# A change to a kernel

A Trainium2 kernel in raw Bass. Each change is traced through the code before it is run; then its result is given, and at the end why.

## The inputs

From the reference program:

~~~python
D_MODEL = 1024
BATCH = 1
SEQ = 2048
DEPTH = 2
BLOCK = 128
MLA_HEADS = 6
MLA_Q_RANK = 192
MLA_KV_RANK = 128
MLA_NOPE = 64
MLA_ROPE = 32
MLA_V = 64
DIFF_HEADS = 4
DIFF_QK = 32
DIFF_V = 64
SWA_HEADS = 6
SWA_KV_HEADS = 2
SWA_DIM = 64
WINDOW = 128
W_MLA = MLA_HEADS * MLA_V
W_DIFF = DIFF_HEADS * DIFF_V
W_SWA = SWA_HEADS * SWA_DIM
D_MIX = W_MLA + W_DIFF + W_SWA
IN_SIZES = (MLA_Q_RANK, MLA_KV_RANK, MLA_ROPE,
            DIFF_HEADS * 2 * DIFF_QK, DIFF_HEADS * 2 * DIFF_QK, W_DIFF,
            W_SWA, SWA_KV_HEADS * SWA_DIM, SWA_KV_HEADS * SWA_DIM,
            D_MIX)
D_IN = sum(IN_SIZES)
REL_BUCKETS = 32
REL_MAX_DIST = 128
BIAS_HEADS = DIFF_HEADS + SWA_HEADS
ROPE_THETA = 10000.0
DEEPNORM_ALPHA = (2 * DEPTH) ** 0.25
DEEPNORM_BETA = (8 * DEPTH) ** -0.25
kernel_name = "hymba_style_mla_diff_swa_encoder"
_drawn_inputs = setup_inputs
def setup_inputs(seed: int = 0) -> dict:
    key = jax.random.key(seed)
    ks = jax.random.split(key, 14)
    f32 = jnp.float32
    nrm = lambda k, shape, sc: jax.random.normal(k, shape, f32) * sc
    return {
        "x": nrm(ks[0], (BATCH, SEQ, D_MODEL), 1.0),
        "w_in": nrm(ks[1], (DEPTH, D_MODEL, D_IN), D_MODEL ** -0.5),
        "mla_q_norm": 1.0 + nrm(ks[2], (DEPTH, MLA_Q_RANK), 0.02),
        "mla_kv_norm": 1.0 + nrm(ks[3], (DEPTH, MLA_KV_RANK), 0.02),
        "mla_w_uq": nrm(ks[4], (DEPTH, MLA_Q_RANK, MLA_HEADS * (MLA_NOPE + MLA_ROPE)), MLA_Q_RANK ** -0.5),
        "mla_w_ukv": nrm(ks[5], (DEPTH, MLA_KV_RANK, MLA_HEADS * (MLA_NOPE + MLA_V)), MLA_KV_RANK ** -0.5),
        "diff_lambda": nrm(ks[6], (DEPTH, 4, DIFF_QK), 0.1),
        "diff_subln": 1.0 + nrm(ks[7], (DEPTH, DIFF_V), 0.02),
        "swa_sink": nrm(ks[8], (DEPTH, SWA_HEADS), 0.5),
        "rel_bias": nrm(ks[9], (REL_BUCKETS, BIAS_HEADS), 0.3),
        "w_out": nrm(ks[10], (DEPTH, D_MIX, D_MODEL), DEEPNORM_BETA * D_MIX ** -0.5),
        "ln_g": 1.0 + nrm(ks[11], (DEPTH, D_MODEL), 0.02),
        "ln_b": nrm(ks[12], (DEPTH, D_MODEL), 0.02),
    }
def setup_inputs(seed=0):
    import zlib
    import numpy as np
    out = dict(_drawn_inputs(seed))
    spreads = {}
    factors = {'mla_q_norm': 8.0,
     'mla_kv_norm': 8.0,
     'mla_w_uq': 3.834,
     'mla_w_ukv': 3.647,
     'diff_lambda': 8.0,
     'diff_subln': 8.0,
     'swa_sink': 64.0,
     'rel_bias': 4.791}
    for name, (base, spread) in spreads.items():
        noise = np.random.default_rng([zlib.crc32(name.encode()), seed]).standard_normal(out[name].shape)
        drawn = base * np.exp(spread * noise) if base else spread * noise
        out[name] = __import__('jax').numpy.asarray(drawn.astype(out[name].dtype))
    for name, factor in factors.items():
        out[name] = (out[name] * factor).astype(out[name].dtype)
    return out
~~~

## The kernel

This version passes the check below. Parts that the changes do not touch are left out, as marked.

~~~python
import math
from contextlib import ExitStack
import numpy as np
import concourse.bass as bass
from concourse import mybir
ALU = mybir.AluOpType
ACT = mybir.ActivationFunctionType
F32 = mybir.dt.float32
F32R = mybir.dt.float32r
AX = mybir.AxisListType
ds = bass.ds
DEPTH = 2
SEQ = 2048
D = 1024
P = 128
KD = D // P
NB = SEQ // P
CH = 512
NCH = SEQ // CH
MLA_HEADS, Q_RANK, KV_RANK, NOPE, ROPE, DV = 6, 192, 128, 64, 32, 64
DIFF_HEADS, DIFF_QK = 4, 32
SWA_HEADS, SWA_KV, SWA_DIM, WINDOW = 6, 2, 64, 128
GRP = SWA_HEADS // SWA_KV
D_MIX = (MLA_HEADS + DIFF_HEADS + SWA_HEADS) * DV
REL_BUCKETS, REL_MAX_DIST = 32, 128
BIAS_HEADS = DIFF_HEADS + SWA_HEADS
ALPHA = float((2 * DEPTH) ** 0.25)
MLA_SCALE = 1.0 / math.sqrt(NOPE + ROPE)
# ... lines 29 to 32 left out
N_RAW, N_SPLIT = 14, 8
N_TILES = N_RAW + N_SPLIT
V_HEADS = MLA_HEADS + DIFF_HEADS + SWA_KV
REL_W = 4 * P - 1
def lam_init(layer):
    return 0.8 - 0.6 * math.exp(-0.3 * layer)
def build(nc, x, w_in, q_norm, kv_norm, w_uq, w_uk, w_uv, lam_vecs, subln, sink, rel_bias,
          w_out, ln_g, ln_b, c_ident, c_rope, c_onehot, c_window, c_sides, c_blocks, c_rows,
          c_pairs, out):
    dram = lambda name, shape: nc.dram_tensor(name, shape, F32).ap()
    skew_d = dram("skew_d", (BIAS_HEADS, P * REL_W))
    band_d = dram("band_d", (BIAS_HEADS, 2, P, 3 * P))
    band_f_d = dram("band_f_d", (SWA_HEADS, P, 3 * P))
    side_d = dram("side_d", (DIFF_HEADS, 32, SEQ))
    block_d = dram("block_d", (32, SEQ))
    raw_d = dram("raw_d", (N_RAW, P, SEQ))
    split_d = dram("split_d", (2, N_SPLIT * P, SEQ))
    mq_d = dram("mq_d", (MLA_HEADS, 2, NOPE + ROPE, SEQ))
    mk_d = dram("mk_d", (MLA_HEADS, 2, NOPE, SEQ))
    kr_d = dram("kr_d", (2, ROPE, SEQ))
    v_d = dram("v_d", (V_HEADS, P, NB, DV))
    o_d = dram("o_d", (D_MIX, SEQ))
    x1_d = dram("x1_d", (SEQ, D))
    with ExitStack() as top:
        ident = top.enter_context(nc.sbuf_tensor("ident", [P, P], F32))
        ident_r = top.enter_context(nc.sbuf_tensor("ident_r", [P, P], F32R))
        ones = top.enter_context(nc.sbuf_tensor("ones", [P, P], F32))
        psum = top.enter_context(nc.psum_tensor("psum", [P, 8, 512], F32))
        shared = (nc, top, ident, ident_r, ones, psum)
        bias_tables(shared, rel_bias, c_ident, c_onehot, c_window, c_sides, c_blocks, c_rows,
                    skew_d, band_d, band_f_d, side_d, block_d)
        for layer in range(DEPTH):
            src = x if layer == 0 else x1_d
            dst = out if layer == DEPTH - 1 else x1_d
# ... lines 67 to 74 stand in the diff
            output_projection(shared, layer, src, raw_d, o_d, subln, w_out, ln_g, ln_b, c_pairs, dst)
def stage(shared, name):
    nc = shared[0]
    ctx = ExitStack()
    used = []
    def sem(n):
        used.append(nc.alloc_semaphore(f"{name}_{n}"))
        return used[-1]
    def clear():
        nc.clear_and_free_semaphores(used)
        nc.all_engine_barrier()
    ctx.callback(clear)
    sb = lambda n, shape, dt=F32: ctx.enter_context(nc.sbuf_tensor(f"{name}_{n}", shape, dt))
    two = lambda n: [sem(f"{n}{b}") for b in range(2)]
    return ctx, sb, sem, two
def bias_tables(shared, rel_bias, c_ident, c_onehot, c_window, c_sides, c_blocks, c_rows,
                skew_d, band_d, band_f_d, side_d, block_d):
    nc, top, ident, ident_r, ones, psum = shared
    ctx, sb, sem, two = stage(shared, "tab")
    with ctx:
        onehot = sb("onehot", [REL_BUCKETS, REL_W])
        table = sb("table", [REL_BUCKETS, BIAS_HEADS])
        spread = sb("spread", [REL_BUCKETS, BIAS_HEADS, P])
        by_rel = sb("by_rel", [P, BIAS_HEADS, REL_W])
        tiles = sb("tiles", [P, BIAS_HEADS, 3 * P])
        tiles_hi = sb("tiles_hi", [P, BIAS_HEADS, 3 * P], F32R)
        tiles_lo = sb("tiles_lo", [P, BIAS_HEADS, 3 * P], F32R)
        window = sb("window", [P, 3 * P])
        sides = sb("sides", [32, 2, SEQ])
        rows = sb("rows", [32, 2])
        far = sb("far", [32, 2, BIAS_HEADS])
        acc = sb("acc", [32, SEQ])
        acc_hi = sb("acc_hi", [32, SEQ], F32R)
        side = sb("side", [32, DIFF_HEADS, SEQ], F32R)
        blocks = sb("blocks", [32, SEQ])
        blocks_r = sb("blocks_r", [32, SEQ], F32R)
        loaded, spread_ready, rel_psum, rel_ready, skewed, toeplitz = (
            sem(n) for n in ("loaded", "spread_ready", "rel_psum", "rel_ready", "skewed", "toeplitz"))
        masked, tiles_ready, side_ready, stored, chain, ones_set = (
            sem(n) for n in ("masked", "tiles_ready", "side_ready", "stored", "chain", "ones_set"))
        scales = [1.0 / DIFF_SCALE] * DIFF_HEADS + [1.0 / SWA_SCALE] * SWA_HEADS
        with nc.Block() as block:
            @block.sync
            def _(sp):
                for dst, src in ((ident[:, :], c_ident), (onehot[:, :], c_onehot), (table[:, :], rel_bias),
                                 (window[:, :], c_window), (sides[:, :, :], c_sides),
                                 (blocks[:, :], c_blocks), (rows[:, :], c_rows)):
                    sp.dma_start(dst, src).then_inc(loaded, 16)
                for n, bucket in enumerate((REL_BUCKETS // 2 - 1, REL_BUCKETS - 1)):
# ... lines 124 to 136 left out
                sp.dma_start(band_d[:, 0].rearrange("h p n -> p h n"), tiles_hi[:, :, :].bitcast(F32)
                             ).then_inc(stored, 16)
                sp.dma_start(band_d[:, 1].rearrange("h p n -> p h n"), tiles_lo[:, :, :].bitcast(F32)
                             ).then_inc(stored, 16)
                sp.wait_ge(side_ready, DIFF_HEADS + 1)
                sp.dma_start(side_d.rearrange("h r n -> r h n"), side[:, :, :].bitcast(F32)).then_inc(stored, 16)
                sp.dma_start(block_d, blocks_r[:, :].bitcast(F32)).then_inc(stored, 16)
                sp.wait_ge(stored, 80)
            @block.gpsimd
            def _(pool):
                nc.gpsimd.memset(ones[:, :], 1.0).then_inc(ones_set, 1)
            @block.tensor
            def _(pe):
                pe.wait_ge(spread_ready, 1)
                for h in range(BIAS_HEADS):
                    if h >= 8:
                        pe.wait_ge(rel_ready, h - 7)
                    nc.tensor.matmul(psum[:, h % 8, 0:REL_W], spread[:, h, :], onehot[:, :],
                                     start=True, stop=True).then_inc(rel_psum, 1)
            @block.scalar
            def _(act):
                for h in range(BIAS_HEADS):
                    act.wait_ge(rel_psum, h + 1)
                    nc.scalar.activation(by_rel[:, h, :], psum[:, h % 8, 0:REL_W], ACT.Copy,
                                         scale=scales[h]).then_inc(rel_ready, 1)
            @block.vector
            def _(dve):
                dve.wait_ge(loaded, 16 * 9)
                dve.wait_ge(ones_set, 1)
                for h in range(BIAS_HEADS):
                    last = nc.vector.tensor_scalar(spread[:, h, :], ones[0:REL_BUCKETS, :], table[:, h:h + 1],
                                                   None, ALU.mult)
                last.then_inc(spread_ready, 1)
                nc.vector.tensor_copy(ident_r[:, :], ident[:, :])
                nc.vector.tensor_copy(blocks_r[:, :], blocks[:, :]).then_inc(side_ready, 1)
                n = 0
                for h in range(DIFF_HEADS):
# ... lines 174 to 176 left out
                    nc.vector.scalar_tensor_tensor(acc[:, :], sides[:, 1, :], far[:, 1, h:h + 1], acc[:, :],
                                                   ALU.mult, ALU.add).then_inc(chain, 1)
                    dve.wait_ge(chain, n + 2)
                    nc.vector.tensor_copy(acc_hi[:, :], acc[:, :]).then_inc(chain, 1)
                    dve.wait_ge(chain, n + 3)
                    nc.vector.tensor_scalar(acc[:, :], acc[:, :], rows[:, 0:1], None, ALU.mult).then_inc(chain, 1)
                    dve.wait_ge(chain, n + 4)
                    nc.vector.scalar_tensor_tensor(side[:, h, :], acc_hi[:, :], rows[:, 1:2], acc[:, :],
                                                   ALU.mult, ALU.add).then_inc(side_ready, 1)
# ... lines 186 to 188 left out
                for h in range(DIFF_HEADS, BIAS_HEADS):
                    last = nc.vector.tensor_tensor(tiles[:, h, :], tiles[:, h, :], window[:, :], ALU.add)
                last.then_inc(masked, 1)
# ... lines 192 to 196 left out
def input_projection(shared, layer, x, w_in, raw_d, split_d):
    nc, top, ident, ident_r, ones, psum = shared
    ctx, sb, sem, two = stage(shared, f"in{layer}")
    with ctx:
# ... lines 201 to 210 left out
        hi_stored, lo_stored = sem("hi_stored"), sem("lo_stored")
        x_turned, x_hi_ready, x_lo_ready = sem("x_turned"), sem("x_hi_ready"), sem("x_lo_ready")
        w_hi_ready, w_lo_ready, h_psum = sem("w_hi_ready"), sem("w_lo_ready"), sem("h_psum")
        act_out, dve_out = sem("act_out"), sem("dve_out")
        w_tiles = w_in[layer]
        half = SEQ // 2
# ... lines 217 to 221 left out
        with nc.Block() as block:
            @block.sync
            def _(sp):
# ... lines 225 to 270 left out
            def _(pool):
                pool.sem_inc(h_psum, 2)
                with pool.Fori(0, N_TILES // 2) as i:
                    for b in range(2):
                        pool.wait_ge(w_loaded[b], i * 16 + 16)
                        pool.wait_ge(h_psum, i * 2 + (b + 1))
                        nc.gpsimd.tensor_tensor(w_hi[:, b], w_raw[:, b], ones[:, :].unsqueeze(1).broadcast_to(
                            [P, KD, P]), ALU.mult).then_inc(w_hi_ready, 1)
                        pool.wait_ge(w_hi_ready, i * 2 + (b + 1))
                        nc.gpsimd.tensor_tensor(w_lo[:, b], w_raw[:, b], w_hi[:, b], ALU.subtract
                                                ).then_inc(w_lo_ready, 1)
# ... lines 282 to 364 left out
def latent_projection(shared, layer, raw_d, q_norm, kv_norm, w_uq, w_uk, w_uv, c_rope,
                      mq_d, mk_d, kr_d, v_d):
    nc, top, ident, ident_r, ones, psum = shared
    ctx, sb, sem, two = stage(shared, f"lat{layer}")
    QW = MLA_HEADS * (NOPE + 2 * ROPE)
    RANK_B = Q_RANK - P
# ... lines 371 to 374 left out
    JOBS = [("kr", None, slice(2 * ROPE, 3 * ROPE))] + [("nope", t, slice(0, P)) for t in range(3)]
    JOBS += [("rot", None, slice(0, P)), ("rot", None, slice(0, 2 * ROPE))] + [("key", 6 + t, slice(0, P)) for t in range(3)]
    DVE_OPS = ["kr_a", "kr_b", "lo0", "lo1", "lo2", "lo3", "a0", "b0", "a1", "b1", "lo4", "lo5", "lo6", "lo7", "lo8"]
    after = {name: n + 1 for n, name in enumerate(DVE_OPS)}
    freed = ["lo1", "lo2", "lo3", "a0", "b0", "b1", "lo6", "lo7", "lo8"]
    with ctx:
# ... lines 381 to 428 left out
        with nc.Block() as block:
# ... lines 430 to 464 left out
            def _(pool):
# ... lines 466 to 492 left out
            def _(pe):
                def turn_values(t):
                    pe.wait_ge(vt_loaded, 16 * (t + 1))
                    for q in range(4):
# ... lines 497 to 499 left out
                        for b in range(4):
                            last = nc.tensor.transpose(psum[:, n % 2, b * P:(b + 1) * P],
                                                       vt[:, (4 * q + b) * P:(4 * q + b + 1) * P], ident[:, :])
                        last.then_inc(v_psum, 1)
                turn_values(0)
                pe.wait_ge(sq_ready, 2)
                for b in range(NB):
                    at = slice(b * P, (b + 1) * P)
                    nc.tensor.matmul(psum[:, 2, b:b + 1], squares[:, 0, at], ones[:, 0:1], start=True, stop=False)
                    last = nc.tensor.matmul(psum[:, 2, b:b + 1], squares[0:RANK_B, 1, at], ones[0:RANK_B, 0:1],
                                            start=False, stop=True)
                last.then_inc(sums, 1)
                pe.wait_ge(sq_ready, 3)
                for b in range(NB):
                    last = nc.tensor.matmul(psum[:, 3, b:b + 1], squares[:, 0, b * P:(b + 1) * P], ones[:, 0:1],
                                            start=True, stop=True)
                last.then_inc(sums, 1)
                turn_values(1)
                turn_values(2)
                for n in range(2 * NB // 4):
# ... lines 520 to 522 left out
                    last = nc.tensor.matmul(psum[:, 4 + n % 4, :], ones[:, :],
                                            diag[:, n % 2].rearrange("p a n -> p (a n)"), start=True, stop=True)
                    last.then_inc(spread, 1)
                for t, (col, kind) in enumerate(TILES):
# ... lines 527 to 529 left out
                    if kind == "q":
                        pe.wait_ge(wq_ready, 4)
                        w_h, w_l, blocks = wq_hi, wq_lo, ((0, 0, P), (1, 1, RANK_B))
                    else:
                        pe.wait_ge(wk_ready, 2)
                        w_h, w_l, blocks = wk_hi, wk_lo, ((2, 0, P),)
# ... lines 536 to 540 left out
                    for n, (w, x_, (b, wb, rows)) in enumerate(terms):
                        for k in range(NCH):
                            last = nc.tensor.matmul(psum[:, 4 * (t % 2) + k, :], w[0:rows, wb, col:col + P],
                                                    x_[0:rows, b, k * CH:(k + 1) * CH],
                                                    start=(n == 0), stop=(n == len(terms) - 1))
                    last.then_inc(proj, 1)
                for b in range(NB):
                    pe.wait_ge(dve_done, after["lo7"]) if b < 4 else pe.wait_ge(v_out, 4 * N_VT + b - 3)
                    at = slice(b * P, (b + 1) * P)
                    for n, (x_, w) in enumerate(((hi, wk_hi), (lo, wk_hi), (hi, wk_lo))):
                        last = nc.tensor.matmul(psum[:, 4 + b % 4, 0:MLA_HEADS * DV], x_[:, 2, at], w[:, 1, :],
                                                start=(n == 0), stop=(n == 2))
                    last.then_inc(v_psum, 1)
            @block.scalar
            def _(act):
                def copy_values(t):
                    if t >= 1:
                        act.wait_ge(v_stored, 16 * t)
                    for q in range(4):
                        n = 4 * t + q
                        act.wait_ge(v_psum, n + 1)
                        nc.scalar.activation(v_turned[:, :, 4 * q:4 * q + 4, :], psum[:, n % 2, :].rearrange(
                            "p (b h d) -> p h b d", b=4, d=DV), ACT.Copy).then_inc(v_out, 1)
# ... lines 564 to 571 left out
                for n in range(3):
                    act.wait_ge(normed, n + 1)
                    nc.scalar.activation(hi[c_rows[n], n, :], c[c_rows[n], n, :], ACT.Copy).then_inc(hi_ready, 1)
                rot_n = 0
                for j, (kind, tile, rows) in enumerate(JOBS):
                    if j >= 2:
                        act.wait_ge(out_stored[j % 2], stored_after[j - 1][j % 2])
                    if tile is None:
                        rot_n += 1
                        act.wait_ge(rotated, rot_n)
                        src = (rot_a if rot_n != 3 else rot2_a)[rows]
                    else:
                        act.wait_ge(proj, tile + 1)
                        src = flat(tile, rows)
                    nc.scalar.activation(out_hi[rows, j % 2, :], src, ACT.Copy).then_inc(act_hi, 1)
                for b in range(NB):
                    n = 4 * N_VT + b
                    act.wait_ge(v_psum, n + 1)
                    nc.scalar.activation(v_mla[:, :, b, :], psum[:, 4 + b % 4, 0:MLA_HEADS * DV].rearrange(
                        "p (h d) -> p h d", d=DV), ACT.Copy).then_inc(v_out, 1)
            @block.vector
            def _(dve):
                for n, (rank, over) in enumerate(NORMS):
                    dve.wait_ge(sums, n + 1)
                    nc.vector.tensor_scalar(means[:, n * NB:(n + 1) * NB], psum[:, 2 + n, 0:NB], over, 1e-6,
                                            ALU.mult, ALU.add).then_inc(means_ready, 1)
                dve.wait_ge(inv_ready, 1)
                def diags(first):
                    for n in range(first, first + NB):
                        if n >= 8 and n % 4 == 0:
                            dve.wait_ge(spread, n // 4 - 1)
                        nc.vector.tensor_scalar(diag[:, n // 4 % 2, n % 4, :], ident[:, :], inv[:, n:n + 1], None,
                                                ALU.mult).then_inc(diag_ready, 1)
                def apply(n):
                    nc.vector.scalar_tensor_tensor(c[c_rows[n], n, :], psum[c_rows[n], 4:8, :].rearrange(
                        "p a n -> p (a n)"), gains[c_rows[n], n:n + 1], c[c_rows[n], n, :], ALU.mult, ALU.mult
# ... lines 608 to 610 left out
                    nc.vector.tensor_tensor(lo[c_rows[n], n, :], c[c_rows[n], n, :], hi[c_rows[n], n, :],
                                            ALU.subtract).then_inc(lo_ready, 1)
                diags(0)
                dve.wait_ge(spread, NB // 4)
                apply(0)
                apply(1)
                diags(NB)
                split(0)
                split(1)
                dve.wait_ge(spread, 2 * NB // 4)
                apply(2)
                kr = JOBS[0][2]
                partner = slice(kr.stop, kr.stop + ROPE)
                nc.vector.tensor_tensor(rot_a[kr], c[kr, 1, :], cos[kr, :], ALU.mult).then_inc(dve_done, 1)
                nc.vector.tensor_tensor(rot_b[kr], c[partner, 1, :], sin[partner, :], ALU.mult).then_inc(dve_done, 1)
                split(2)
                def job_lo(j):
                    kind, tile, rows = JOBS[j]
                    dve.wait_ge(act_hi, j + 1)
                    src = flat(tile, rows) if tile is not None else (rot2_a if j == 5 else rot_a)[rows]
                    nc.vector.tensor_tensor(out_lo[rows, j % 2, :], src, out_hi[rows, j % 2, :], ALU.subtract
                                            ).then_inc(dve_done, 1)
                for j in range(4):
                    job_lo(j)
                dve.wait_ge(proj, R1 + 1)
                nc.vector.tensor_tensor(rot_a[:, :], flat(R1), cos[:, :], ALU.mult).then_inc(dve_done, 1)
                dve.wait_ge(proj, S1 + 1)
                nc.vector.tensor_tensor(rot_b[:, :], flat(S1), sin[:, :], ALU.mult).then_inc(dve_done, 1)
                dve.wait_ge(proj, RS2 + 1)
                low, high = JOBS[5][2], slice(2 * ROPE, P)
                dve.wait_ge(v_stored, 16 * N_VT)
                nc.vector.tensor_tensor(rot2_a[low], flat(RS2, low), cos[low, :], ALU.mult).then_inc(dve_done, 1)
# ... lines 643 to 648 stand in the diff
    ctx, sb, sem, two = stage(shared, f"{kind}{layer}")
    mla = kind == "mla"
    M = 1 if mla else 2
    HEADS = MLA_HEADS if mla else DIFF_HEADS
    K = NOPE + ROPE if mla else P
    OPS = 2
    SLOTS = 2 if mla else 3
    TURN0, N_TURN = 2 * SLOTS, 6 // SLOTS - 1
    PV0, N_PV = TURN0 + N_TURN, 8 - TURN0 - N_TURN
    DEEP = 2 if mla else 4
    SCALE = MLA_SCALE if mla else DIFF_SCALE
    V0 = 0 if mla else MLA_HEADS
    STEPS = 2 * NB
    GROUPS = STEPS // 2
    PAIRS = HEADS // 2
    HALF = SEQ // 2
    HALVES = 2 * M * STEPS
    CHUNKS = 4 // N_TURN
    DRAIN = 4
    with ctx:
        q_op = sb("q_op", [K, 2, OPS, SEQ], F32R)
        k_op = sb("k_op", [K, 2, OPS, SEQ], F32R)
        v_op = sb("v_op", [P, 2, NB, DV])
        probs = sb("probs", [P, DEEP, SEQ])
        turned = sb("turned", [P, 2, NB, 2 * P])
        o_head = sb("o_head", [DV, 2, SEQ])
        odd = sb("odd", [DV, 2, 2 * P])
        total = sb("total", [DV, 2, 2 * P])
        diag = sb("diag", [P, 2, 2, P])
        row_max = sb("row_max", [P, 2, M, 2])
        shift = sb("shift", [P, 2, M])
        row_sum = sb("row_sum", [P, 2, M, 2])
        sums = sb("sums", [P, 2, 4])
        loaded, v_loaded, o_stored = two("loaded"), two("v_loaded"), two("o_stored")
        scored, maxed, shifted, exped, summed, inverted, diag_ready = (
            sem(n) for n in ("scored", "maxed", "shifted", "exped", "summed", "inverted", "diag_ready"))
        turn_done, copied, pv_done, odd_out, total_out, o_ready = (
            two("turn_done"), two("copied"), sem("pv_done"), sem("odd_out"), sem("total_out"), sem("o_ready"))
        if not mla:
# ... lines 688 to 692 left out
            lam_loaded, lam_chain, dots_ready, dots_exp, ratio_ready, mixed = (
                sem(n) for n in ("lam_loaded", "lam_chain", "dots_ready", "dots_exp", "ratio_ready", "mixed"))
        LOADS = 16 * (6 if mla else 18)
        def slot_of(n, m, half):
            at = 2 * (M * (n % STEPS) + m) + half
# ... lines 698 to 700 left out
        def banks(n, m, half):
            slot, _ = slot_of(n, m, half)
            return psum[:, 2 * slot:2 * slot + 2, :]
        def exp_target(n, m):
            return probs[:, n % DEEP, :] if m == 0 else probs1[:, n % 2, :]
        def done_by(first, n, lag):
            return n - lag < STEPS and (n >= lag or not first)
        def group_at(first, n, lag):
            return (n - lag) // 2 if (n - lag) % 2 == 0 and done_by(first, n, lag) else None
        with nc.Block() as block:
            @block.sync
            def _(sp):
                def load(head, b):
                    one = lambda ap: ap.rearrange("o r n -> (o r) n")
                    inc = lambda dst, src: sp.dma_start(dst.bitcast(F32), src).then_inc(loaded[b], 16)
                    if mla:
                        for part in range(2):
                            inc(q_op[:, b, part, :], one(mq_d[ds(head, 1), part]))
                            inc(k_op[0:NOPE, b, part, :], one(mk_d[ds(head, 1), part]))
                            inc(k_op[NOPE:K, b, part, :], kr_d[part])
                    else:
                        for m in range(2):
                            for r, (pq, pk) in enumerate(((0, 0), (1, 0), (0, 1))):
                                at = slice(r * DIFF_QK, (r + 1) * DIFF_QK)
                                row = head * (2 * DIFF_QK) + m * DIFF_QK
                                inc(q_op[at, b, m, :], split_d[pq, ds(row, DIFF_QK), :])
                                inc(k_op[at, b, m, :], split_d[pk, ds(row + (T_DK - T_DQ) * P, DIFF_QK), :])
                            inc(q_op[3 * DIFF_QK:P, b, m, :], one(side_d[ds(head, 1)]))
                            inc(k_op[3 * DIFF_QK:P, b, m, :], block_d)
                        for part in range(2):
                            inc(band[:, b, part, :], one(band_d[ds(head, 1), part]))
                    sp.dma_start(v_op[:, b].rearrange("p b d -> p (b d)"),
                                 v_d[ds(head + V0, 1)].rearrange("o p b d -> (o p) (b d)")).then_inc(v_loaded[b], 16)
                def store(head, b):
                    sp.wait_ge(o_ready, (head + 1) * (NB // 2) + N_PV)
                    row = head * DV + V0 * DV
                    sp.dma_start(o_d[ds(row, DV), :], o_head[:, b, :]).then_inc(o_stored[b], 16)
                if not mla:
                    sp.dma_start(vecs[:, :, :], lam_vecs[layer:layer + 1].rearrange("o a n -> o (a n)")
                                 .partition_broadcast(P)).then_inc(lam_loaded, 16)
                for b in range(2):
                    load(b, b)
                with sp.Fori(0, PAIRS - 1) as i:
                    for b in range(2):
                        store(i * 2 + b, b)
                        load(i * 2 + (b + 2), b)
                for b in range(2):
                    store(HEADS - 2 + b, b)
                for b in range(2):
                    sp.wait_ge(o_stored[b], 16 * (PAIRS + 1))
# ... lines 751 to 755 left out
            def _(pe):
                def scores(i, n, m, half):
                    b, qb = n // NB, n % NB
                    at = slice(qb * P, (qb + 1) * P)
                    slot, free = slot_of(n, m, half)
                    if qb == 0 and m == 0 and half == 0:
                        pe.wait_ge(loaded[b], i * LOADS + LOADS)
                    pe.wait_ge(exped, i * HALVES + (free + SLOTS))
                    if mla:
                        terms = [(q_op[:, b, x_, at], y_) for x_, y_ in ((0, 0), (0, 1), (1, 0))]
                    else:
                        terms = [(q_op[:, b, m, at], m)]
                    pieces = [] if mla else band_pieces(qb)
                    ops = [(c, q, k_op[:, b, y_, c * CH:(c + 1) * CH], slice(0, CH)) for q, y_ in terms
                           for c in (2 * half, 2 * half + 1)]
                    ops += [(a // CH, ident_r[:, :], band[:, b, part, off:off + z - a], slice(a % CH, a % CH + z - a))
                            for part in range(2) for a, z, off in pieces if a // CH // 2 == half]
                    for n_, (c, q, k_, cols) in enumerate(ops):
                        first = all(o[0] != c for o in ops[:n_])
                        final = all(o[0] != c for o in ops[n_ + 1:])
                        last = nc.tensor.matmul(psum[:, 2 * slot + c % 2, cols], q, k_, start=first, stop=final)
                    last.then_inc(scored, 1)
                def turns(i, n, c):
                    if mla:
                        pe.wait_ge(exped, i * HALVES + (2 * n + c // 2 + 1 + SLOTS))
                    else:
                        pe.wait_ge(mixed, i * (2 * STEPS) + (2 * n + c // 2 + 1))
                    pe.wait_ge(copied[c % N_TURN], i * (CHUNKS * STEPS) + (CHUNKS * n + c // N_TURN + 1))
                    for k in range(4):
                        kb = 4 * c + k
                        last = nc.tensor.transpose(psum[:, TURN0 + c % N_TURN, k * P:(k + 1) * P],
                                                   probs[:, n % DEEP, kb * P:(kb + 1) * P], ident[:, :])
                    last.then_inc(turn_done[c % N_TURN], 1)
                def pv(i, g, chunk):
                    b = g // (NB // 2) % 2
                    bank = PV0 + g % N_PV
                    if chunk == 0:
                        if g % (NB // 2) == 0:
                            pe.wait_ge(v_loaded[b], i * 16 + 16)
# ... lines 795 to 797 left out
                    for kb in range(4 * chunk, 4 * chunk + 4):
                        e = kb % 2
                        last = nc.tensor.matmul(psum[e * DV:(e + 1) * DV, bank, 0:2 * P], v_op[:, b, kb, :],
                                                turned[:, g % 2, kb, :], start=(kb < 2), stop=(kb >= NB - 2))
                    if chunk == 3:
                        pe.wait_ge(diag_ready, i * STEPS + (2 * g + 2))
                        last = nc.tensor.matmul(psum[0:DV, bank, 2 * P:4 * P], ones[:, 0:DV],
# ... lines 805 to 822 left out
                def turn_of_diff(i, n, first):
                    early, late = group_at(first, n, 3), group_at(first, n, 4)
                    for m in range(M):
                        old = n - 2 + m
# ... lines 827 to 903 left out
                def maximum(i, n, m, half):
                    s = M * n + m
                    dve.wait_ge(scored, i * HALVES + (2 * s + half + 1))
                    nc.vector.tensor_reduce(row_max[:, n % 2, m, half:half + 1], banks(n, m, half), AX.XY, ALU.max
                                            ).then_inc(maxed, 1)
# ... lines 909 to 1001 left out
    nc, top, ident, ident_r, ones, psum = shared
    ctx, sb, sem, two = stage(shared, f"win{layer}")
    SQ0, SK0 = (T_SQ - T_DQ) * P, (T_SK - T_DQ) * P
    O0 = (MLA_HEADS + DIFF_HEADS) * DV
    RING, TURN0, PV = 5, 5, 7
    LOADS = 16 * 6
    H = SWA_HEADS
# ... lines 1009 to 1011 left out
        k_lo = sb("k_lo", [P, SWA_KV, SEQ], F32R)
        v_op = sb("v_op", [P, SWA_KV, NB, DV])
# ... lines 1014 to 1016 left out
        probs = sb("probs", [P, 2, H, 3 * P])
# ... lines 1018 to 1026 left out
        consts, zeroed, negated, scored, topped, exped, gapped, sink_exped = (
            sem(n) for n in ("consts", "zeroed", "negated", "scored", "topped", "exped", "gapped", "sink_exped"))
        denoms, inverted, scaled, turn_done, copied, pv_done, o_ready, o_stored = (
            sem(n) for n in ("denoms", "inverted", "scaled", "turn_done", "copied", "pv_done", "o_ready", "o_stored"))
# ... lines 1031 to 1033 left out
        for qb in range(NB):
# ... lines 1035 to 1068 left out
            def _(pool):
                nc.gpsimd.memset(k_lo[SWA_DIM:P, :, :].bitcast(F32), 0.0).then_inc(zeroed, 1)
            @block.tensor
            def _(pe):
                def scores(qb, h):
                    u, (a, z) = H * qb + h, window(qb)
                    w = (z - a) * P
                    keys, at = slice(a * P, z * P), slice(qb * P, (qb + 1) * P)
                    if h == 0 and (qb == 0 or (z - 1) * P % CH == 0):
                        pe.wait_ge(loaded[(z - 1) * P // CH], LOADS)
                    if u >= RING:
                        pe.wait_ge(exped, u - RING + 1)
                    dst = psum[:, u % RING, 0:w]
                    nc.tensor.matmul(dst, q_op[:, h, at], k_op[:, h // GRP, keys], start=True, stop=False)
                    nc.tensor.matmul(dst, q_op[:, h, at], k_lo[:, h // GRP, keys], start=False, stop=True
                                     ).then_inc(scored, 1)
# ... lines 1085 to 1201 left out
def output_projection(shared, layer, x, raw_d, o_d, subln, w_out, ln_g, ln_b, c_pairs, dst):
    nc, top, ident, ident_r, ones, psum = shared
    ctx, sb, sem, two = stage(shared, f"out{layer}")
    CO = 2 * P
# ... lines 1206 to 1209 left out
    MS, RT = 6, 7
# ... lines 1211 to 1256 left out
                def store(n):
                    sp.wait_ge(shifted, n + 1)
                    sp.dma_start(dst[n * P:(n + 1) * P, :], res[:, n % 2, :]).then_inc(y_stored[n % 2], 16)
# ... lines 1260 to 1336 left out
            def _(act):
                def squares(c):
                    act.wait_ge(o_loaded[c % 2], 16 * (c // 2 + 1))
                    if c >= 2:
                        act.wait_ge(sq_psum, c - 1)
                    nc.scalar.activation(sq[:, c % 2], o_in[:, c % 2, B0:B1, :], ACT.Square).then_inc(sq_ready, 1)
                def high(c):
                    act.wait_ge(gated, c + 1)
                    if c >= 2:
                        act.wait_ge(y_psum, TB * (c - 1))
                    nc.scalar.activation(z_hi[:, c % 2], o_in[:, c % 2], ACT.Copy).then_inc(z_hi_ready, 1)
                squares(0)
                for k in range(KD):
                    act.wait_ge(w_loaded[k % RAW], 16 * (k // RAW + 1))
                    nc.scalar.activation(w_hi[:, k, :], w_raw[:, k % RAW, :], ACT.Copy).then_inc(w_hi_ready, 1)
                    if k == 3:
                        high(0)
                squares(1)
                for c in range(1, NCO):
                    high(c)
                    if c + 1 < NCO:
                        squares(c + 1)
            @block.gpsimd
            def _(pool):
                nc.gpsimd.memset(half_neg[:, :], -0.5).then_inc(const_ready, 1)
                pool.wait_ge(consts, 64)
                pool.wait_ge(const_ready, 1)
                def rms(c):
                    pool.wait_ge(mean_ready, c + 1)
                    if c >= 2:
                        pool.wait_ge(spread_ready, c - 1)
                    nc.gpsimd.tensor_tensor(rms_inv[:, c % 2, :], mean_sq[:, c % 2, :], half_neg[:, :], ALU.pow
                                            ).then_inc(rms_ready, 1)
                rms(0)
                for n in range(NB):
                    e = n % 2
                    if n % TB == 0 and n // TB + 1 < NCO:
                        rms(n // TB + 1)
                    pool.wait_ge(moments_ready, 2 * (n + 1))
                    nc.gpsimd.tensor_tensor(rstd[:, e:e + 1], moments[:, e, 1:2], half_neg[:, 0:1], ALU.pow
                                            ).then_inc(rstd_ready, 1)
                    pool.wait_ge(centred, n + 1)
                    nc.gpsimd.tensor_tensor(res[:, e, :], res[:, e, :], g_row[:, :], ALU.mult).then_inc(scaled, 1)
                    pool.wait_ge(scaled, n + 1)
                    nc.gpsimd.tensor_tensor(res[:, e, :], res[:, e, :], b_row[:, :], ALU.add).then_inc(shifted, 1)
# ... lines 1382 to 1462 left out
    half = REL_BUCKETS // 2
# ... lines 1464 to 1478 left out
    kb, qb = np.arange(NB)[:, None], np.arange(SEQ)[None, :] // P
# ... lines 1480 to 1534 left out
~~~

## The check

Each version is built for the chip and then run in the instruction-level simulator with its race detector on. The run must end, and the outputs must be finite and agree with the reference within bounds. A version can fail by a data race, a semaphore race, a deadlock, NaN or inf, wrong values, a read of memory that it has not written, or a refusal by the build. The simulator fills memory that was never written with NaN and refuses most reads of bytes that still belong to an earlier tile.

## Change 1, to the kernel above

~~~diff
--- before.py
+++ after.py
@@ -67,8 +67,7 @@
             input_projection(shared, layer, src, w_in, raw_d, split_d)
             latent_projection(shared, layer, raw_d, q_norm, kv_norm, w_uq, w_uk, w_uv, c_rope,
                               mq_d, mk_d, kr_d, v_d)
-            full_attention(shared, layer, "mla", lam_vecs, mq_d, mk_d, kr_d, split_d, v_d,
-                           band_d, side_d, block_d, o_d)
+            latent_attention(shared, layer, mq_d, mk_d, kr_d, v_d, o_d)
             full_attention(shared, layer, "diff", lam_vecs, mq_d, mk_d, kr_d, split_d, v_d,
                            band_d, side_d, block_d, o_d)
             window_attention(shared, layer, sink, split_d, v_d, band_f_d, o_d)
@@ -643,6 +642,258 @@
                 nc.vector.tensor_tensor(rot2_b[low], flat(RS2, high), sin[high, :], ALU.mult).then_inc(dve_done, 1)
                 for j in range(4, len(JOBS)):
                     job_lo(j)
+def latent_attention(shared, layer, mq_d, mk_d, kr_d, v_d, o_d):
+    nc, top, ident, ident_r, ones, psum = shared
+    ctx, sb, sem, two = stage(shared, f"mla{layer}")
+    K, H = NOPE + ROPE, MLA_HEADS
+    HALF = SEQ // 2
+    UNITS, STEPS = 2 * H, 2 * H * NB
+    QB = HALF // P
+    LEAD, LAG, RING = 4, 2, 6
+    S0, A0, PV, AUX = 0, 4, 6, 7
+    Z_AT, M_AT = 5, NB - LEAD + 1
+    DRAIN = Z_AT + 1
+    on_pool = [kb for kb in range(NB) if kb % 3 != 2]
+    on_dve = [kb for kb in range(NB) if kb % 3 == 2]
+    with ctx:
+        q_hi = sb("q_hi", [P, 2, SEQ], F32R)
+        q_lo = sb("q_lo", [K, 2, SEQ], F32R)
+        k_hi = sb("k_hi", [P, 2, SEQ], F32R)
+        k_lo = sb("k_lo", [K, 2, SEQ], F32R)
+        v_op = sb("v_op", [P, 2, NB, DV])
+        probs = sb("probs", [P, RING, HALF])
+        sum_pool = sb("sum_pool", [P, 2, HALF])
+        sum_dve = sb("sum_dve", [P, 2, HALF])
+        o_raw = sb("o_raw", [P, 2, CH])
+        o_out = sb("o_out", [P, 2, CH])
+        row_max = sb("row_max", [P, 2, QB, 2])
+        neg_max = sb("neg_max", [P, 2, QB])
+        m_rows = sb("m_rows", [QB, 2, P], F32R)
+        a_loaded, s_loaded, v_loaded, m_loaded = two("a_loaded"), two("s_loaded"), two("v_loaded"), two("m_loaded")
+        ones_set, swept, maxed, negated, m_turned, m_copied = (
+            sem(n) for n in ("ones_set", "swept", "maxed", "negated", "m_turned", "m_copied"))
+        scored, exped, pool_added, dve_added, pv_done, pv_copied, z_psum, o_ready = (
+            sem(n) for n in ("scored", "exped", "pool_added", "dve_added", "pv_done", "pv_copied", "z_psum", "o_ready"))
+        inverted, o_stored = sem("inverted"), two("o_stored")
+        def adds_before(blocks, s):
+            u, kb = s // NB, s % NB
+            return u * (len(blocks) - 1) + max(sum(b < kb for b in blocks) - 1, 0)
+        def sweep_banks(g):
+            return A0 if g >= NB else (A0, S0, S0 + 2)[g % 3]
+        with nc.Block() as block:
+            @block.sync
+            def _(sp):
+                def load(h):
+                    b = h % 2
+                    inc = lambda dst, src, s: sp.dma_start(dst.bitcast(F32), src).then_inc(s[b], 16)
+                    inc(q_hi[0:K, b, :], mq_d[h, 0], a_loaded)
+                    inc(k_hi[0:NOPE, b, :], mk_d[h, 0], a_loaded)
+                    inc(k_hi[NOPE:K, b, :], kr_d[0], a_loaded)
+                    inc(q_lo[:, b, :], mq_d[h, 1], s_loaded)
+                    inc(k_lo[0:NOPE, b, :], mk_d[h, 1], s_loaded)
+                    inc(k_lo[NOPE:K, b, :], kr_d[1], s_loaded)
+                    sp.dma_start(v_op[:, b].rearrange("p b d -> p (b d)"), v_d[h].rearrange("p b d -> p (b d)")
+                                 ).then_inc(v_loaded[b], 16)
+                def store(u):
+                    h, c = u // 2, u % 2
+                    sp.wait_ge(o_ready, u + 1)
+                    dst = o_d[h * DV:(h + 1) * DV, c * HALF:(c + 1) * HALF].rearrange("d (a n) -> a d n", n=CH)
+                    for a in range(2):
+                        sp.dma_start(dst[a], o_out[a * DV:(a + 1) * DV, u % 2, :]).then_inc(o_stored[u % 2], 16)
+                load(0)
+                load(1)
+                for u in range(UNITS):
+                    store(u)
+                    if u % 2 == 1 and u // 2 + 2 < H:
+                        sp.wait_ge(pv_done, (u + 1) * NB)
+                        load(u // 2 + 2)
+                for b in range(2):
+                    sp.wait_ge(o_stored[b], 16 * UNITS)
+            @block.tensor
+            def _(pe):
+                def sweep(g):
+                    u, qb, half = g // NB, g % NB // 2, g % 2
+                    h, c = u // 2, u % 2
+                    b = h % 2
+                    if g % (2 * NB) == 0:
+                        pe.wait_ge(a_loaded[b], 48 * (h // 2 + 1))
+                    if g >= NB:
+                        pe.wait_ge(maxed, g)
+                    elif g >= 3:
+                        pe.wait_ge(maxed, g - 2)
+                    at = slice(c * HALF + qb * P, c * HALF + (qb + 1) * P)
+                    for n in range(2):
+                        keys = slice(half * HALF + n * CH, half * HALF + (n + 1) * CH)
+                        last = nc.tensor.matmul(psum[:, sweep_banks(g) + n, :], q_hi[0:K, b, at], k_hi[0:K, b, keys],
+                                                start=True, stop=True)
+                    last.then_inc(swept, 1)
+                def turn_max(u):
+                    pe.wait_ge(negated, u + 1)
+                    if u >= 2:
+                        pe.wait_ge(inverted, u - 1)
+                    nc.tensor.transpose(psum[0:QB, AUX, 0:P], neg_max[:, u % 2, :], ident[:, :]).then_inc(m_turned, 1)
+                def scores(s):
+                    u, kb = s // NB, s % NB
+                    h, c = u // 2, u % 2
+                    b = h % 2
+                    if kb == 0:
+                        pe.wait_ge(m_loaded[u % 2], 16 * (u // 2 + 1))
+                        if c == 0:
+                            pe.wait_ge(s_loaded[b], 48 * (h // 2 + 1))
+                        if s == 0:
+                            pe.wait_ge(ones_set, 1)
+                            pe.wait_ge(maxed, NB)
+                    if s >= 2:
+                        pe.wait_ge(exped, s - 1)
+                    keys = slice(kb * P, (kb + 1) * P)
+                    for m, (k_, q_, rows) in enumerate(((k_hi, q_hi, K + 1), (k_hi, q_lo, K), (k_lo, q_hi, K))):
+                        for a in range(2):
+                            at = slice(c * HALF + a * CH, c * HALF + (a + 1) * CH)
+                            last = nc.tensor.matmul(psum[:, S0 + 2 * (s % 2) + a, :], k_[0:rows, b, keys],
+                                                    q_[0:rows, b, at], start=(m == 0), stop=(m == 2))
+                    last.then_inc(scored, 1)
+                def product(s):
+                    u, kb = s // NB, s % NB
+                    b = u // 2 % 2
+                    if kb == 0:
+                        pe.wait_ge(v_loaded[b], 16 * (u // 4 + 1))
+                        if u >= 1:
+                            pe.wait_ge(pv_copied, u)
+                    pe.wait_ge(exped, s + 1)
+                    for a in range(2):
+                        last = nc.tensor.matmul(psum[a * DV:(a + 1) * DV, PV, :], v_op[:, b, kb, :],
+                                                probs[:, s % RING, a * CH:(a + 1) * CH],
+                                                start=(kb == 0), stop=(kb == NB - 1))
+                    last.then_inc(pv_done, 1)
+                def total(u):
+                    pe.wait_ge(dve_added, (u + 1) * len(on_dve))
+                    if u + 1 < UNITS:
+                        pe.wait_ge(m_copied, u + 2)
+                    for a in range(2):
+                        last = nc.tensor.matmul(psum[a * DV:(a + 1) * DV, AUX, :], ones[:, 0:DV],
+                                                sum_dve[:, u % 2, a * CH:(a + 1) * CH], start=True, stop=True)
+                    last.then_inc(z_psum, 1)
+                for g in range(NB):
+                    sweep(g)
+                turn_max(0)
+                for g in range(NB, NB + LEAD):
+                    sweep(g)
+                for s in range(STEPS + DRAIN):
+                    u, kb = s // NB, s % NB
+                    if s < STEPS:
+                        scores(s)
+                        if kb == M_AT and u + 1 < UNITS:
+                            turn_max(u + 1)
+                        if s + NB + LEAD < STEPS:
+                            sweep(s + NB + LEAD)
+                    if LAG <= s < STEPS + LAG:
+                        product(s - LAG)
+                    if kb == Z_AT and u >= 1:
+                        total(u - 1)
+            @block.scalar
+            def _(act):
+                def shift(u):
+                    act.wait_ge(m_turned, u + 1)
+                    nc.scalar.activation(m_rows[:, u % 2, :], psum[0:QB, AUX, 0:P], ACT.Copy).then_inc(m_copied, 1)
+                    act.wait_ge(m_copied, u + 1)
+                    h, c = u // 2, u % 2
+                    act.dma_start(q_hi[K:K + 1, h % 2, c * HALF:(c + 1) * HALF].bitcast(F32),
+                                  m_rows[:, u % 2, :].bitcast(F32)).then_inc(m_loaded[u % 2], 16)
+                def raw_out(u):
+                    act.wait_ge(pv_done, NB * (u + 1))
+                    if u >= 2:
+                        act.wait_ge(o_ready, u - 1)
+                    nc.scalar.activation(o_raw[:, u % 2, :], psum[:, PV, :], ACT.Copy).then_inc(pv_copied, 1)
+                shift(0)
+                for s in range(STEPS + LAG + 1):
+                    u, kb = s // NB, s % NB
+                    if kb == LAG and u >= 1:
+                        raw_out(u - 1)
+                    if s < STEPS:
+                        act.wait_ge(scored, s + 1)
+                        if s >= RING:
+                            act.wait_ge(pv_done, s - RING + 1)
+                            act.wait_ge(pool_added, adds_before(on_pool, s - RING + 1))
+                            act.wait_ge(dve_added, adds_before(on_dve, s - RING + 1) + (s - RING + 1) // NB)
+                        nc.scalar.activation(probs[:, s % RING, :].rearrange("p (a n) -> p a n", n=CH),
+                                             psum[:, S0 + 2 * (s % 2):S0 + 2 * (s % 2) + 2, :], ACT.Exp, scale=MLA_SCALE
+                                             ).then_inc(exped, 1)
+                    if kb == M_AT and u + 1 < UNITS:
+                        shift(u + 1)
+            @block.gpsimd
+            def _(pool):
+                for b in range(2):
+                    last = nc.gpsimd.memset(k_hi[K:K + 1, b, :].bitcast(F32), 1.0)
+                last.then_inc(ones_set, 1)
+                done = 0
+                for u in range(UNITS):
+                    acc = sum_pool[:, u % 2, :]
+                    if u >= 2:
+                        pool.wait_ge(dve_added, (u - 1) * len(on_dve))
+                    for n, kb in enumerate(on_pool[1:]):
+                        s = u * NB + kb
+                        pool.wait_ge(exped, s + 1)
+                        first = probs[:, (u * NB + on_pool[0]) % RING, :] if n == 0 else acc
+                        if n:
+                            pool.wait_ge(pool_added, done)
+                        nc.gpsimd.tensor_tensor(acc, first, probs[:, s % RING, :], ALU.add).then_inc(pool_added, 1)
+                        done += 1
+            @block.vector
+            def _(dve):
+                def maximum(g):
+                    u, qb, half = g // NB, g % NB // 2, g % 2
+                    dve.wait_ge(swept, g + 1)
+                    bank = sweep_banks(g)
+                    nc.vector.tensor_reduce(row_max[:, u % 2, qb, half:half + 1], psum[:, bank:bank + 2, :], AX.XY,
+                                            ALU.max).then_inc(maxed, 1)
+                def negate(u):
+                    dve.wait_ge(maxed, NB * (u + 1))
+                    if u >= 2:
+                        dve.wait_ge(m_turned, u - 1)
+                    nc.vector.tensor_reduce(neg_max[:, u % 2, :], row_max[:, u % 2, :, :], AX.X, ALU.max, negate=True
+                                            ).then_inc(negated, 1)
+                def add(s):
+                    u, kb = s // NB, s % NB
+                    acc, n = sum_dve[:, u % 2, :], on_dve.index(kb)
+                    dve.wait_ge(exped, s + 1)
+                    if n == 1 and u >= 2:
+                        dve.wait_ge(z_psum, u - 1)
+                    if n >= 2:
+                        dve.wait_ge(dve_added, u * len(on_dve) + n - 1)
+                    if n >= 1:
+                        first = probs[:, (u * NB + on_dve[0]) % RING, :] if n == 1 else acc
+                        nc.vector.tensor_tensor(acc, first, probs[:, s % RING, :], ALU.add).then_inc(dve_added, 1)
+                def join(u):
+                    dve.wait_ge(pool_added, (u + 1) * (len(on_pool) - 1))
+                    dve.wait_ge(dve_added, (u + 1) * len(on_dve) - 1)
+                    nc.vector.tensor_tensor(sum_dve[:, u % 2, :], sum_dve[:, u % 2, :], sum_pool[:, u % 2, :], ALU.add
+                                            ).then_inc(dve_added, 1)
+                def divide(u):
+                    dve.wait_ge(z_psum, u + 1)
+                    dve.wait_ge(pv_copied, u + 1)
+                    if u >= 2:
+                        dve.wait_ge(o_stored[u % 2], 32 * (u // 2))
+                    nc.vector.reciprocal(o_out[:, u % 2, :], psum[:, AUX, :]).then_inc(inverted, 1)
+                    dve.wait_ge(inverted, u + 1)
+                    nc.vector.tensor_tensor(o_out[:, u % 2, :], o_raw[:, u % 2, :], o_out[:, u % 2, :], ALU.mult
+                                            ).then_inc(o_ready, 1)
+                for g in range(NB):
+                    maximum(g)
+                negate(0)
+                for g in range(NB, NB + LEAD):
+                    maximum(g)
+                for s in range(STEPS + DRAIN + 2):
+                    u, kb = s // NB, s % NB
+                    if s < STEPS and kb == M_AT and u + 1 < UNITS:
+                        negate(u + 1)
+                    if s + NB + LEAD < STEPS:
+                        maximum(s + NB + LEAD)
+                    if 1 <= s <= STEPS and (s - 1) % NB in on_dve:
+                        add(s - 1)
+                    if kb == 2 and u >= 1:
+                        join(u - 1)
+                    if kb == Z_AT + 1 and u >= 1:
+                        divide(u - 1)
 def full_attention(shared, layer, kind, lam_vecs, mq_d, mk_d, kr_d, split_d, v_d, band_d, side_d,
                    block_d, o_d):
     nc, top, ident, ident_r, ones, psum = shared
~~~

### Trace

1. The diff in order.
   - Hunk 1 replaces the "mla" call of `full_attention` by `latent_attention`, with the same DRAM sources `mq_d`, `mk_d`, `kr_d`, `v_d` and the same sink `o_d`.
   - Hunk 2 adds that function. Its SBUF tensors are `q_hi/q_lo/k_hi/k_lo`, `v_op`, `probs` (ring of 6), `sum_pool`, `sum_dve`, `o_raw`, `o_out`, the maxima and `m_rows`.
   - PSUM: banks 0-3 scores, 4-5 sweep, 6 product, 7 AUX.
   - The semaphores are new. There are programs for sync, tensor, scalar, gpsimd and vector.

2. Space: the four operand tensors take 4 x 16 KiB, `v_op` 8, `probs` 24, the sums 16, `o_raw` and `o_out` 8. That is about 120 KiB plus small tensors, far below the limit.

3. Loads. `load(h)` posts three DMAs on `a_loaded[b]`, three on `s_loaded[b]` and one on `v_loaded[b]`. The waits are `48 * (h // 2 + 1)` and `16 * (u // 4 + 1)`, which are full totals. Could `load(2)` overwrite live operands? It waits `pv_done >= 32`. Product 31 follows exped 32, hence every score of head 0, and the sweeps of head 0 are earlier on PE. That reload is ordered.

4. The extra row. `k_hi[96:97]` is written by the Pool memset, and `scores(0)` waits `ones_set`. `q_hi[96:97]` is written by the ACT DMA from `m_rows`, and `scores` waits `m_loaded[u % 2] >= 16 * (u // 2 + 1)`. Rows 97-127 are never read: the scores use 97 or 96 rows and the sweep 96. The DMA pairs a [1,1024] destination with an [8,128] source. Counts agree, and the order qb*128+p matches the columns. Whether the builder accepts unequal shapes is not settled by the printed lines, and the Trainium skill does not say.

5. Sweep banks. g = 0,1,2 use banks 4, 0, 2, and g = 3 reuses 4 after `maxed >= 1`. g = 16 waits `maxed >= 16`. `scores(0)` waits `maxed >= 16` before taking banks 0-1. For s >= 2, `exped >= s-1` frees bank pair s%2. No two engines meet there.

6. AUX bank 7, used by `turn_max`, `total`, `shift` and `divide`.
   - `turn_max(u+1)` waits `inverted >= u`, so `divide(u-1)` has read.
   - `total(u)` waits `m_copied >= u+2`, so ACT has read the transposed maxima.
   - For the last unit, `total(11)` has no `turn_max(12)` before it. Is `divide(10)` finished? `total(11)` waits `dve_added >= 60`, which `join(11)` posts, and the DVE waited `inverted >= 11` inside `divide(10)` before that. The skill's PSUM page makes a same-bank overlap of two engines an error; the chain through `join` prevents it.

7. Product bank 6: `product(16)` waits `pv_copied >= 1`, and `raw_out(0)` waits `pv_done >= 16`. Product 15 is issued at PE step 17, before it. ACT at step 18 runs `raw_out(0)` and then needs scored 19, which PE issued ahead of the blocked product. No cycle.

8. Sums. `on_pool` is 0,1,3,4,6,7,9,10,12,13,15 (11 blocks, 10 adds). `on_dve` is 2,5,8,11,14 (4 adds plus the join makes 5). `join(0)` waits `pool_added >= 10` and `dve_added >= 4`. `sum_pool` reuse at u=2 waits `dve_added >= 5`, which is after `join(0)`. `sum_dve` reuse waits `z_psum >= u-1`. All counts fit.

9. The ring `probs`, depth 6, is written by ACT and read by PE, Pool and DVE. At step s the write replaces step s-6, under `pool.wait`-type guards on ACT: `act.wait_ge(pool_added, adds_before(on_pool, s - RING + 1))`. The helper returns `u * (len(blocks) - 1) + max(sum(b < kb for b in blocks) - 1, 0)`.
   - Step s=6 writes slot 0, old block 0. `adds_before(on_pool, 1)`: the blocks below 1 are {0}, so 1-1 = 0. The wait is `pool_added >= 0`, which is empty.
   - Who reads slot 0? The first Pool add (n=0, kb=1) has `first = probs[:, (u * NB + on_pool[0]) % RING, :]`, that is slot 0, plus slot 1. It waits only `exped >= 2` and posts `pool_added` 1.
   - So freeing slot 0 needs `pool_added >= 1`, while the guard asks 0. Block 0 has no add of its own; it is consumed by the add counted for block 1.

10. Does another chain order that Pool read before the s=6 activation? The other waits at s=6 are `scored >= 7`, `pv_done >= 1` and `dve_added >= 0`. `scores(6)` waits `exped >= 5`; PE's sweeps wait `maxed`; product 0 waits `exped >= 1`. The only Pool post PE consumed is `ones_set`, from before the adds. DVE first consumes `pool_added` in `join(0)`, at step 18. At s=7 the guard becomes 1, but that comes after the write. Nothing orders the Pool read of slot 0 against the ACT write.

11. The same on DVE: s=8 writes slot 2, old block 2. `adds_before(on_dve, 3)` = 0, plus 3//16 = 0. The reader is `add(5)`, which takes slots 2 and 5 and posts `dve_added` 1. Does the sweep chain order it? `scores(8)` follows `sweep(27)`, which waits `maxed >= 27`, that is `maximum(26)`. In DVE's step 6, `maximum(26)` is issued before `add(5)`. So the chain stops one instruction short, and this is a second unordered read.

12. A middle trip, u=5, block 0: s = 86, `adds_before(on_pool, 81)` = 50 + 0, while the add reading that slot posts the 51st. The gap repeats in every unit. Ordinary blocks are fine: old block 3 gives blocks {0,1,3} = 2 adds, exactly the add that reads it. The end of a unit gives the full 10.

13. Output: `o_out` reuse waits `32 * (u // 2)`, and the final wait `16 * UNITS` = 192 is six units of 32 on each buffer. These agree.

14. Weighing: on typical durations the Pool add finishes well before step 6, so values would probably be right and nothing deadlocks. Yet by semaphores the slot-0 read (Pool) and overwrite (ACT) are unordered on every unit, as are slot-2-type reads on DVE. The race detector should name `probs` first. The remaining alternatives are a shape refusal of the `m_rows` DMA, or a detector that sees only real overlaps. The forecast is a data race.

Verdict before the run: it fails with a data race (chance of passing: 17 in 100).

### Result

The version failed with a data race.

~~~text
RaceCondition: Single-core race (core 0)
WRITE(mla0_probs) without proper synchronization with prior op READ(mla0_probs) which is Pool instruction #74, but this WRITE is only synchronized with Pool instructions through #73.
Prior Instruction I-5833 :  PL TensorTensor wait:S[mla0_exped]>=2 out=[dt.float32@mla0_sum_pool_set:[[2048, 128], [1, 1024]]] in=[dt.float32@mla0_probs_set:[[6144, 128], [1, 1024]], dt.float32@mla0_probs_set+1024:[[6144, 128], [1, 1024]]] op=AluOpType.add  update:S[mla0_pool_added]++1
Current Instruction I-4824 : ACT Activation wait:S[mla0_dve_added]>=0 out=[dt.float32@mla0_probs_set:[[6144, 128], [1, 1024]]] in=[dt.float32@psum_set:[[4096, 128], [1, 1024]], 0, 0.10206207261596577, 0] func=ActivationFunctionType.Exp  update:S[mla0_exped]++1
Prior Instruction Traceback:
  File
~~~

## Trying a fix

Steps 9 and 11 found this. Pool TensorTensor I-5833 is #74, the first add; ACT's I-4824 overwrites `mla0_probs` ordered only through #73, with `dve_added>=0` printed. `adds_before` must ask one add once a list's first block is reached, curing Pool and DVE together.

~~~diff
--- before.py
+++ after.py
@@ -678,5 +678,5 @@
         def adds_before(blocks, s):
             u, kb = s // NB, s % NB
-            return u * (len(blocks) - 1) + max(sum(b < kb for b in blocks) - 1, 0)
+            return u * (len(blocks) - 1) + max(sum(b < kb for b in blocks) - 1, int(kb > blocks[0]))
         def sweep_banks(g):
             return A0 if g >= NB else (A0, S0, S0 + 2)[g % 3]
~~~

At s=6 ACT now waits for `pool_added` 1, whose add needs only `exped` 2; at s=8 it waits for `dve_added` 1 from `add(5)`, which needs `exped` 6. Later units only add whole-unit totals, and kb=0 still asks no extra add, so no wait cycle arises. Counts for later blocks are unchanged. What remains is a fault hidden by this early stop, such as another race or the numerical agreement of the new function; the other printed handoffs balance. Chance of passing: 85 in 100.

The patched version passed the check.

The pass confirms that the one-line floor in `adds_before` removes the reported race and that no second one shows; the patched version was not run on a chip. It cures the fault for Pool and DVE, though the DVE half was not run alone. "Counts for later blocks are unchanged" is false: for DVE, old blocks 3 and 4 now ask 1, not 0, which s=8 already awaited. ACT gives up only overlap with unfinished readers. No other printed place needs mending.

## Why change 1 failed

The rule comes from the code and the message: an overwrite must be ordered after the add reading the old bytes, here by waiting for a count that includes it, since step 10 finds no other chain. A running sum that opens with two blocks has no add for its first block, so subtracting one from the number of blocks reached gives a count one too low there, and right counts from the second block on. Nothing protected these lines before the change, because the function and its ring are new.

A chip is exposed too: the Trainium skill's architecture page says that engines run in parallel and are ordered only by semaphores, and that unsynchronised access to the same memory is a real hazard. Whether the values would really go wrong was not run.

The trace in hindsight. Step 9 decided it, and step 10 ruled out another ordering chain; both hold. The first result settles step 4's doubt: the program was built and simulated, so the `m_rows` DMA from [8,128] to one row of 1024 was accepted. It also answers step 14: the detector reports a pair by missing order. The second fault, of step 11, is not named by the message and was not run alone. By the code it stands, and the patched version lacks it: `adds_before(on_dve, 3)` is now max(0, 1) = 1.

To carry over. When a running sum takes its first two ring slots in one add, check by hand that the count guarding the refill of the first slot includes that add, or that another chain of waits orders the refill after it, for each engine that reads the ring.
